# A change to a kernel

A Trainium2 kernel in raw Bass. Each change is traced through the code before it is run; then its result is given, and at the end why.

## The inputs

From the reference program:

~~~python
D_MODEL = 1024
BATCH = 1
SEQ = 256
DEPTH = 2
N_MIXERS = 2
N_LRU_LAYERS = (DEPTH + 1) // 2
N_POOL_LAYERS = DEPTH // 2
D_FF = 11 * D_MODEL // 4
D_RNN = 5 * D_MODEL // 4
LRU_HEADS = 16
LRU_HEAD_DIM = D_RNN // LRU_HEADS
CONV_WIDTH = 4
LRU_C = 8.0
POOL_WINDOWS = (2, 4, 8, 16)
POOL_GROUPS = len(POOL_WINDOWS)
POOL_GROUP_DIM = D_MODEL // POOL_GROUPS
PLE_DIM = 256
RMS_EPS = 1e-6
DA_HEADS = 4
DA_QK_DIM = 64
DA_V_DIM = 2 * DA_QK_DIM
DA_QK_WIDTH = DA_HEADS * 2 * DA_QK_DIM
DA_WIDTH = DA_HEADS * DA_V_DIM
ROPE_THETA = 500000.0
ROT_DIM = DA_QK_DIM // 4
Q_BLOCK = 128
HG_HEADS = 4
HG_K_DIM = 128
HG_V_DIM = 128
HG_K_WIDTH = HG_HEADS * HG_K_DIM
HG_V_WIDTH = HG_HEADS * HG_V_DIM
HG_CHUNK = 64
FFN_HIDDEN = -(-8 * D_MODEL // (3 * 256)) * 256
NORM_EPS = 1e-6
IN_SIZES = (DA_QK_WIDTH, DA_QK_WIDTH, DA_WIDTH,
            HG_K_WIDTH, HG_K_WIDTH, HG_K_WIDTH, HG_V_WIDTH, HG_V_WIDTH,
            D_MODEL, D_MODEL)
IN_WIDTH = sum(IN_SIZES)
def setup_inputs(seed=0):
    out = dict(first_inputs(seed))
    for name, value in second_inputs(seed + 1).items():
        if name != "x":
            out[name + "_2"] = value
    return out
def setup_inputs(seed=0):
    import zlib
    import numpy as np
    out = dict(_drawn_inputs(seed))
    spreads = {}
    factors = {'lru_b_a': 24.319,
     'lru_b_x': 8.0,
     'da_norm_2': 4.692,
     'hg_norm_2': 7.232,
     'ffn_norm_2': 2.906,
     'final_norm_2': 8.271}
    for name, (base, spread) in spreads.items():
        noise = np.random.default_rng([zlib.crc32(name.encode()), seed]).standard_normal(out[name].shape)
        drawn = base * np.exp(spread * noise) if base else spread * noise
        out[name] = __import__('jax').numpy.asarray(drawn.astype(out[name].dtype))
    for name, factor in factors.items():
        out[name] = (out[name] * factor).astype(out[name].dtype)
    return out
~~~

## The kernel

This version passes the check below. Parts that the changes do not touch are left out, as marked.

~~~python
from contextlib import ExitStack
import numpy as np
import concourse.bass as bass
from concourse import mybir
F32 = mybir.dt.float32
F32R = mybir.dt.float32r
I32 = mybir.dt.int32
U8 = mybir.dt.uint8
ALU = mybir.AluOpType
ACT = mybir.ActivationFunctionType
AX_X = mybir.AxisListType.X
P = 128
S = 256
# ... lines 14 to 17 left out
R = 1280
RT = R // P
HD = 80
GT = 5
EPS = 1e-6
BW = 2048
FC = 256
# ... lines 25 to 27 left out
AHEAD = 2
HEADS = 4
LEVELS = (128, 64, 32, 16, 8, 4, 2, 1)
POOL_WINDOWS = (2, 4, 8, 16)
ROT = 8
TWO_PI = 6.283185307179586
PI_HI, PI_MID = 6.28125, 0.0019350051879882812
PI_LO = TWO_PI - PI_HI - PI_MID
ROUND = 12582912.0
LAM_INIT = [0.8 - 0.6 * float(np.exp(-0.3 * l)) for l in range(2)]
XN = 0
SIL, PROD = 2048, 3072
GATE_L, UP_L, UP = 0, 512, 1024
SIG = 2048
PTOK = 8192
EARLY = 8192, 10240
L_R = 0
L_XB = 2560
L_XC = L_XB + RT * (S + 3) + 2
L_GELU = L_XC + RT * S
L_IG = L_GELU + RT * S
BAND = L_IG + RT * S
POOL_M, POOL_B, POOL_S = 4096, 6144, 7168
Z, Q_B, V_B, A_QK, A_V, G_B, GATE_A, GATE_B = 2048, 4096, 5120, 6144, 8192, 9216, 10240, 12288
LOGF, TMP, KK = 14336, 16384, 18432
NRM_DA, NRM_HG, LAM = 20480, 20992, 21504
ATT = 21760
PROB, W_ATT, W_T = A_QK, A_QK + 1024, A_QK + 1536
K_SUM = GATE_A
QK_T = GATE_B
SQUARES, TURNER = 22016, 22528
SCRATCH = 22784
assert BAND + 2 * 2 * GT * 384 <= SCRATCH
def head_pieces():
    out = []
    for head in range(8):
        row = 0
        while row < HD:
            at = head * HD + row
            n = min(HD - row, P - at % P)
            out.append((head, row, at // P, at % P, n))
            row += n
    return out
def build(nc, a, out):
    ctx = ExitStack()
    def sb(name, shape, dt=F32):
        return ctx.enter_context(nc.sbuf_tensor(name, shape, dt))
    def sem(name):
        return ctx.enter_context(nc.semaphore(name))
    with ctx:
        raw = sb("raw", [P, RAW, BW])
        hi = sb("hi", [P, RING, BW], F32R)
        lo = sb("lo", [P, RING, BW], F32R)
        h = sb("h", [P, T, D])
        xT = sb("xT", [P, RT, 2, S], F32R)
# ... lines 83 to 89 left out
        scr = sb("scr", [P, SCRATCH])
        stat = sb("stat", [P, 132])
        rrow = sb("rrow", [P, S])
        conv_w = sb("conv_w", [P, 4, RT])
        lru_c = sb("lru_c", [P, 4, RT])
        cpos = sb("cpos", [P, 6, RT])
# ... lines 96 to 101 left out
        psA = ctx.enter_context(nc.psum_tensor("psA", [P, 4, 512], F32))
        psD = ctx.enter_context(nc.psum_tensor("psD", [P, 4, 512], F32))
        def view(at, *shape):
            n = int(np.prod(shape))
            v = scr[:, at:at + n]
            names = "abcd"[:len(shape)]
            if len(shape) == 1:
                return v
            return v.rearrange(f"p ({' '.join(names)}) -> p {' '.join(names)}", **dict(zip(names[1:], shape[1:])))
        xn = view(XN, T, D)
        tmp_att = view(PROB, T * 512)
        level_words = view(POOL_M, len(LEVELS), P).bitcast(I32)
        turner = view(TURNER, T, P)
        squares = view(SQUARES, 512).bitcast(mybir.dt.bfloat16).rearrange("p (c d) -> p c d", c=2)
        sil, prod = view(SIL, 2, 2 * S), view(PROD, 2, 2 * S)
        gate_l, up_l, up = view(GATE_L, 2, S), view(UP_L, 2, S), view(UP, 2, 2, S)
        raw_landed = [sem(f"raw_landed{i}") for i in range(RAW)]
        hi_ready, lo_ready, block_used = sem("hi_ready"), sem("lo_ready"), sem("block_used")
        x_loaded = [sem(f"x_loaded{i}") for i in range(2 * T)]
        first_landed, early_landed = sem("first_landed"), [sem(f"early_landed{i}") for i in range(2)]
        consts_loaded, gain_loaded = sem("consts_loaded"), sem("gain_loaded")
        band_zeroed, band_loaded = sem("band_zeroed"), sem("band_loaded")
        p_loaded, pool_loaded, mix_loaded = sem("p_loaded"), sem("pool_loaded"), sem("mix_loaded")
        param_loaded, param_turned = sem("param_loaded"), sem("param_turned")
        ident_loaded, first_gain_loaded, gains_loaded, gains_turned, gains_ready = sem("ident_loaded"), sem("first_gain_loaded"), sem("gains_loaded"), sem("gains_turned"), sem("gains_ready")
        h_ready, ssq_ready, mean_ready, rms_ready = sem("h_ready"), sem("ssq_ready"), sem("mean_ready"), sem("rms_ready")
        hg_ready, turner_ready = sem("hg_ready"), sem("turner_ready")
        rstd_ready, row_done, row_ready, z_ready = sem("rstd_ready"), sem("row_done"), sem("row_ready"), sem("z_ready")
        ssq2_ready, sum2_ready, rms2_ready = sem("ssq2_ready"), sem("sum2_ready"), sem("rms2_ready")
        query_evac = sem("query_evac")
        gate_l_ready, up_l_ready, gate_summed, up_summed = sem("gate_l_ready"), sem("up_l_ready"), sem("gate_summed"), sem("up_summed")
        first_hi, first_lo = sem("first_hi"), sem("first_lo")
        turned, xTh_ready, xT_ready = sem("turned"), sem("xTh_ready"), sem("xT_ready")
        silu_ready, prod_ready = sem("silu_ready"), sem("prod_ready")
        prod_hi_ready, prod_lo_ready = sem("prod_hi_ready"), sem("prod_lo_ready")
        dve_step, act_step = sem("dve_step"), sem("act_step")
        eps_ready, cpos_exp, cpos_ready = sem("eps_ready"), sem("cpos_exp"), sem("cpos_ready")
        xb_ready, xc_ready, gates_done, gates_ready = sem("xb_ready"), sem("xc_ready"), sem("gates_done"), sem("gates_ready")
        tanh_ready, decay_ready, mult_ready = sem("tanh_ready"), sem("decay_ready"), sem("mult_ready")
        gate_in, rows_biased = sem("gate_in"), sem("rows_biased")
        gelu_ready, y_ready, sig_ready = sem("gelu_ready"), sem("y_ready"), sem("sig_ready")
        angles_ready, rope_ready = sem("angles_ready"), sem("rope_ready")
        proj_evac, forget_evac, forget_abs = sem("proj_evac"), sem("forget_evac"), sem("forget_abs")
# ... lines 145 to 159 left out
        def columns(w, c, n=FC):
# ... lines 161 to 183 left out
        BLOCKS = {"norm": 0, "renorm": 0, "rescale": 0, "ffn": 3 * CH, "lru": 2 * R // FC + R // (2 * P), "pool": 1, "ple": KT // 2 + 1,
# ... lines 185 to 196 left out
        gain_rows = scr[0:KT, POOL_B:POOL_B + P], scr[0:(len(gains) - 1) * KT, POOL_S:POOL_S + P]
        NPAR = 8 * RT + 4 * HEADS
        param_rows = scr[0:NPAR, POOL_B + P:POOL_B + 2 * P]
        gain_cols = slice(0, 1), slice(1, len(gains))
# ... lines 201 to 203 left out
        NP, NL = len(PROJ), len(LEVELS)
# ... lines 205 to 213 left out
        def _(sp):
# ... lines 215 to 230 left out
            for stage, nxt in zip(plan, plan[1:] + [("end",)]):
# ... lines 232 to 249 left out
                if kind == "lru":
                    w_in = a["lru_w_in"][0]
                    half = R // FC
                    srcs = [columns(w_in, half + c) for c in range(half)] + [columns(w_in, c) for c in range(half)]
                    srcs += [rows(a["lru_w_out"][0], c) for c in range(R // (2 * P))]
                if kind == "pool":
                    src = a["pool_w"][0].rearrange("g (k p) d -> p (g k) d", p=P)
                    srcs = [src]
                if kind == "ple":
                    srcs = [rows(a["ple_w_proj"][stage[2]], 0)] + [rows(a["ple_w_gate"][stage[2]], c) for c in range(KT // 2)]
                if kind == "mix":
                    l = stage[1]
                    srcs = [columns(a["w_in_2"][l], c) for c, _ in PROJ[:QUERY]]
                    srcs += [half_rows(a["w_in_2"][l], PROJ[i - i % 2][0], i % 2) for i in range(QUERY, NP)]
                    srcs += [rows(a["w_a_2"][l], c) for c in range(2)] + [rows(a["w_b_2"][l], c) for c in range(2)]
                    srcs += [rows(a["w_o_2"][l], c) for c in range(4)]
                for src in srcs:
                    load(n, n, src)
                    n += 1
            assert n == TOTAL
            sp.wait_ge(row_scaled, 2)
            sp.dma_start(out[0, 0:P, :], h[:, 0, :]).then_inc(stored, 16)
            sp.wait_ge(row_scaled, 3)
            sp.dma_start(out[0, P:2 * P, 512:D], h[:, 1, 512:D]).then_inc(stored, 16)
            sp.wait_ge(stored, 16 * 3)
        @block.gpsimd
        def _(pool):
            band = view(BAND, 2, 2, GT, 384)
            pool.memset(scr[:, BAND:BAND + 2 * 2 * GT * 384], 0.0).then_inc(band_zeroed, 1)
            pool.dma_start(param_rows[0:4 * RT, :], a["lru_conv_w"][0].rearrange("k (f p) -> (k f) p", p=P)).then_inc(param_loaded, 16)
            for i, v in enumerate((a["lru_conv_b"], a["lru_b_a"], a["lru_b_x"], a["lru_a_param"])):
                pool.dma_start(param_rows[(4 + i) * RT:(5 + i) * RT, :], v[0].rearrange("(f p) -> f p", p=P)).then_inc(param_loaded, 16)
            for l in range(2):
                for e in range(2):
                    at = 8 * RT + (2 * l + e) * HEADS
                    pool.dma_start(param_rows[at:at + HEADS, :], a["hg_lb_logits_2"][e, l, :].rearrange("(f p) -> f p", p=P)).then_inc(param_loaded, 16)
            for i, g in enumerate(gains[1:]):
                pool.dma_start(gain_rows[1][i * KT:(i + 1) * KT, :], g.rearrange("(k p) -> k p", p=P)).then_inc(gains_loaded, 16)
            for t_, src in ((level_words, a["c_level"]), (rope_in[:], a["c_freq"]),
                            (pos_i[:], a["positions_2"].rearrange("b (t p) -> p (b t)", p=P))):
                pool.dma_start(t_, src, allow_slow_non_contiguous=True).then_inc(consts_loaded, 16)
            pool.wait_ge(band_zeroed, 1)
            pool.wait_ge(hi_ready, RAW + 2)
            for m, w in enumerate((a["lru_w_a"][0], a["lru_w_x"][0])):
                for head, row, tile, part, cnt in head_pieces():
                    col = head * HD - (tile - 1) * P
                    for g in range(2):
                        pool.dma_start(band[part:part + cnt, m, g, tile, col:col + HD],
                                       w[8 * g + head, row:row + cnt, :]).then_inc(band_loaded, 16)
            if row_gains:
                pool.dma_start(gain[:], row_gains[0].rearrange("(o d) -> o d", o=1).broadcast_to([P, D])).then_inc(gain_loaded, 16)
            rescaled = updates = 0
            for stage, nxt in zip(plan, plan[1:] + [("end",)]):
                kind = stage[0]
                if kind == "renorm":
                    pool.wait_ge(gain_loaded, 16 * (rescaled + 1))
                    for i, (t, c) in enumerate(BY_COLUMNS):
                        pool.wait_ge(h_ready, 2 * T * updates + i + 1)
                        cs = slice(512 * c, 512 * (c + 1))
                        pool.tensor_tensor(xn[:, t, cs], h[:, t, cs], gain[:, cs], ALU.mult).then_inc(hg_ready, 1)
                    rescaled += 1
                    if rescaled < len(row_gains):
                        pool.wait_ge(hg_ready, 2 * T * rescaled)
                        pool.dma_start(gain[:], row_gains[rescaled].rearrange("(o d) -> o d", o=1).broadcast_to([P, D])).then_inc(gain_loaded, 16)
                if kind == "pool":
                    pool.wait_ge(pool_loaded, 48)
                    pool.tensor_tensor(view(POOL_B, D), view(POOL_B, D), view(POOL_S, D), ALU.mult).then_inc(rows_biased, 1)
                if kind in ("ffn", "lru", "pool", "ple", "mix", "renorm", "rescale"):
                    updates += 1
                if kind == "lru":
# ... lines 320 to 333 left out
        def rows_of(ps, t, c, k0=0, k1=4):
            return (ps[:, 0:P * (k1 - k0)].rearrange("p (k s) -> p k s", k=k1 - k0),
                    (slice(4 * c + k0, 4 * c + k1), slice(t * P, (t + 1) * P)))
# ... lines 337 to 341 left out
        pool_pieces = [(psA[:, q, :].rearrange("p (k s) -> p k s", k=2), (slice(2 * q, 2 * q + 2), slice(0, S))) for q in range(4)]
        def ple_piece():
            return psA[:, 1, :].rearrange("p (k s) -> p k s", k=2), (slice(8, 10), slice(0, S))
        rec_pieces = [(psD[:, c, :].rearrange("p (k s) -> p k s", k=2), (slice(4 + 2 * c, 6 + 2 * c), slice(0, S))) for c in range(2)]
# ... lines 346 to 348 left out
        half_of = (slice(0, 512), slice(512, D))
        col = lambda c: stat[:, c:c + 1]
# ... lines 351 to 355 left out
        def _(act):
# ... lines 357 to 376 left out
            def split_first():
                cs = slice(BW // 2, BW)
# ... lines 379 to 400 left out
            def norm_rows(parts, n_next, early=None):
# ... lines 402 to 416 left out
                for part in parts[3:]:
                    piece(*part, nth=st["gain"])
                st["gain"] += 1
            def norm_stats(late=False):
                k = st["norm"]
                st["norm"] = k + 1
                act.activation(col(SPARE), eps[:, 1:2], ACT.Sqrt)
                for t in range(T):
                    for c in range(2):
# ... lines 426 to 429 left out
                        act.activation(squares[:, c, :], h[:, t, half_of[c]], ACT.Square, accum_out=col(SSQ + 2 * t + c)).then_inc(ssq_ready, 1)
                        if c == 0:
                            act.wait_ge(ssq_ready, 2 * T * k + 2 * t + 1)
                            act.activation(col(MEAN_A + t), col(SSQ + 2 * t), ACT.Identity, bias=eps[:, 0:1], scale=1.0 / D).then_inc(mean_ready, 1)
                    act.wait_ge(ssq_ready, 2 * T * k + 2 * t + 2)
                    act.wait_ge(mean_ready, T * k + t + 1)
                    act.activation(col(ROOT + t), col(SSQ + 2 * t + 1), ACT.Sqrt, bias=col(MEAN_A + t), scale=1.0 / D).then_inc(rms_ready, 1)
                if late:
                    st["rstd"] += 1
                if late and st["renorm"]:
                    st["renorm"] = 0
                    act.wait_ge(hg_ready, 2 * T)
                    for t, c in BY_ROWS:
                        if (t, c) == (1, 0):
                            act.wait_ge(ssq2_ready, 2)
                        act.activation(squares[:, c, :], xn[:, t, half_of[c]], ACT.Square, accum_out=col(SSQ2 + 2 * t + c)).then_inc(ssq2_ready, 1)
# ... lines 446 to 450 left out
            act.activation(col(SPARE), eps[:, 1:2], ACT.Copy)
            n = 0
            def constants(part):
                if part == 0:
                    act.wait_ge(cpos_exp, 1)
                    act.activation(cpos[:, 1, :], cpos[:, 0, :], ACT.Exp, scale=-1.0).then_inc(cpos_exp, 1)
                if part == 1:
# ... lines 458 to 460 left out
                if part == 2:
                    act.wait_ge(lb_in, 1)
                    act.activation(lbt[:, 6, :, :], lbt[:, 2, :, :], ACT.Sigmoid, scale=-1.0).then_inc(lb_out, 1)
                if part == 3:
                    act.activation(lbt[:, 4, :, :], lbt[:, 3, :, :], ACT.Exp, scale=-1.0).then_inc(lb_out, 1)
                if part == 4:
                    act.wait_ge(lb_out, 2)
                    act.activation(lbt[:, 5, :, :], lbt[:, 4, :, :], ACT.Ln, bias=eps[:, 1:2]).then_inc(lb_out, 1)
            for stage, nxt in zip(plan, plan[1:] + [("end",)]):
# ... lines 470 to 475 left out
                if kind == "rescale":
# ... lines 477 to 479 left out
                    act.activation(xn[:, 1, half_of[0]], xn[:, 1, half_of[0]], ACT.Copy, scale=col(RSTD + 1)).then_inc(last_scaled, 1)
# ... lines 481 to 483 left out
                if kind == "pool":
                    norm_stats()
                    split_through(n + 1)
                    for part in pool_pieces:
                        piece(*part, nth=st["gain"])
# ... lines 489 to 492 left out
                if kind == "ffn":
# ... lines 494 to 516 left out
                    act.activation(col(SPARE), eps[:, 1:2], ACT.Silu)
# ... lines 518 to 527 left out
                    if st["ffn"] == 0:
                        constants(0)
                        act.activation(col(SPARE), eps[:, 1:2], ACT.Silu)
# ... lines 531 to 541 left out
                    n += 3 * (CH - 3)
                    st["split"] += 3 * (CH - 3)
                    for b in range(4):
                        if b < 3:
                            split_to(n)
                        if b == 0:
                            gate_half(n + 1)
                        if b == 1:
                            silu(c0 + CH - 1, CH - 1)
                            up_half(n + 1)
                        if b == 2:
                            prod_high(c0 + CH - 1, CH - 1)
                        if b == 2 and nxt[0] == "ple":
                            piece(*ple_piece())
                        n += 1
                    st["ffn"] += 1
                    st["rows"] += 3
                    st["updates"] += 1
                if kind == "lru":
                    half = R // FC
                    gelu = view(L_GELU, RT, S)
                    r, ig, th = view(L_R, RT, S), view(L_IG, RT, S), view(L_XB, RT, S)
                    def recurrent_gates(g):
                        for ft in range(g * GT, (g + 1) * GT):
                            act.wait_ge(gates_done, ft + 1)
                            act.activation(r[:, ft, :], psD[:, ft % 4, 0:S], ACT.Sigmoid, bias=lru_c[:, 1, ft:ft + 1]).then_inc(gates_ready, 1)
                            act.activation(ig[:, ft, :], psD[:, ft % 4, S:2 * S], ACT.Sigmoid, bias=lru_c[:, 2, ft:ft + 1]).then_inc(gates_ready, 1)
                    def half_tanh(g):
                        act.wait_ge(cpos_ready, 2)
                        act.wait_ge(gates_ready, 2 * GT * (g + 1))
                        for ft in range(g * GT, (g + 1) * GT):
                            act.activation(th[:, ft, :], r[:, ft, :], ACT.Tanh, scale=cpos[:, 4, ft:ft + 1]).then_inc(tanh_ready, 1)
                    def recurrent_decay(g):
                        act.wait_ge(tanh_ready, GT * (g + 1))
                        for ft in range(g * GT, (g + 1) * GT):
                            act.activation(r[:, ft, :], r[:, ft, :], ACT.Exp, scale=cpos[:, 5, ft:ft + 1]).then_inc(decay_ready, 1)
                        v = th[:, g * GT:(g + 1) * GT, :]
                        act.activation(v, v, ACT.Sqrt).then_inc(mult_ready, 1)
                    def gelus(ft0, ft1):
                        v = gelu[:, ft0:ft1, :]
                        act.wait_ge(gate_in, ft1 // 2)
                        act.activation(v, v, ACT.Gelu_apprx_tanh).then_inc(gelu_ready, 1)
                    for i in range(2 * half):
                        split_to(n)
                        if i == 0:
                            norm_stats(late=True)
                        if i == half + 2:
                            half_tanh(1)
                        if i == half + 3:
                            recurrent_decay(1)
                        n += 1
                        if i == half:
                            recurrent_gates(0)
                            half_tanh(0)
                        if i == half + 1:
                            recurrent_decay(0)
                            gelus(0, 4)
                            recurrent_gates(1)
                        if i == half + 2:
                            for c in range(2):
                                act.wait_ge(y_ready, c + 1)
                                piece(view(L_XC, RT, S)[:, 2 * c:2 * c + 2, :], c, turns=False)
                    gelus(4, RT)
                    split_to(n)
                    act.wait_ge(block_used, n)
                    for c in range(2, RT // 2):
                        act.wait_ge(y_ready, c + 1)
                        piece(view(L_XC, RT, S)[:, 2 * c:2 * c + 2, :], (slice(2 * c, 2 * c + 2), slice(0, S)), turns=False)
                    for i in range(R // (2 * P)):
                        if i < R // (2 * P) - 1:
                            split_to(n)
                        n += 1
                    st["rows"] += 3
                    st["updates"] += 1
                if kind == "ple":
# ... lines 617 to 623 left out
                    act.activation(col(SPARE), eps[:, 1:2], ACT.Sigmoid)
# ... lines 625 to 627 left out
                    def gate(t, c, n=n, rows_=st["rows"], rstd=st["rstd"]):
# ... lines 629 to 631 left out
                        else:
                            act.wait_ge(rows_done, rows_ - 3 + 2 * c + t + 1)
                        act.activation(view(SIG, T, D)[:, t, half_of[c]], psD[:, 2 * t + c, :], ACT.Sigmoid, scale=col(RSTD + t)).then_inc(sig_ready, 1)
                    st["gate"] = gate
                    st["updates"] += 1
                if kind == "mix":
# ... lines 638 to 641 left out
                    near, cross = view(XN, 8, P), view(XN + 1024, 8, P)
# ... lines 643 to 649 left out
                    def soft(d):
                        act.wait_ge(forget_abs, FORGET * l + 2 * (d + 1))
                        exponential(slice(d * HS, (d + 1) * HS))
                        if not l and d:
                            constants(3)
                        logarithm(slice(d * HS, (d + 1) * HS))
                        if not l and d:
                            constants(4)
                    def complement(d):
                        ds = slice(d * HS, (d + 1) * HS)
# ... lines 660 to 678 left out
                    def take(i):
                        act.wait_ge(pair_done, (NL + 1) * l + i + 2)
                        act.activation(near if i < 0 else cross, pairs, ACT.Copy).then_inc(pair_taken, 1)
# ... lines 682 to 696 left out
                    for i, (c, first) in enumerate(PROJ):
# ... lines 698 to 730 left out
                        if i == 5 and l:
                            act.wait_ge(gap_ready, 2)
                            exponential(slice(0, 2 * HS))
                        if i == 6 and l:
                            logarithm(slice(0, 2 * HS))
# ... lines 736 to 739 left out
                        if i >= QUERY and i % 2:
                            act.wait_ge(rstd_ready, st["rstd"])
                            at, wide, fn = {AQ: (A_QK, 512, ACT.Copy), AK: (A_QK + 1024, 512, ACT.Copy), AV: (A_V, 512, ACT.Copy),
                                            IB: (V_B, 512, ACT.Copy), GB_: (G_B, 512, ACT.Tanh),
                                            16: (GATE_A, D, ACT.Tanh), 20: (GATE_B, D, ACT.Tanh)}[first]
                            j = (c - first) // 2
                            to = view(at, T, wide)[:, :, 512 * j:512 * (j + 1)]
                            for t in range(T):
# ... lines 748 to 751 left out
                                act.activation(to[:, t, :], psA[:, t, :], fn, scale=col((FACTOR if fn == ACT.Tanh else RSTD) + t)).then_inc(proj_evac, 1)
# ... lines 753 to 757 left out
                    for part in att_pieces:
                        piece(*part)
# ... lines 760 to 764 left out
                    for part in rec_pieces:
                        piece(*part)
                    n += 4
                    split_through(n)
                    for part in merge_pieces[:3]:
                        piece(*part)
# ... lines 771 to 779 left out
        def _(dve):
# ... lines 781 to 795 left out
            def split_first(c):
                cs = slice(c * BW // 2, (c + 1) * BW // 2)
# ... lines 798 to 800 left out
            def first_high():
                cs = slice(0, BW // 2)
# ... lines 803 to 837 left out
            def root(t):
# ... lines 839 to 841 left out
                step(dve.tensor_scalar(col(MEAN + t), col(SSQ + 2 * t + 1), 1.0 / D, col(MEAN_A + t), ALU.mult, ALU.add))
                dve.wait_ge(rms_ready, T * k + t + 1)
                step(dve.reciprocal(col(INV + t), col(ROOT + t)))
                settle()
                step(dve.scalar_tensor_tensor(col(STEP + t), col(INV + t), col(MEAN + t), col(INV + t), ALU.mult, ALU.mult))
                step(dve.tensor_scalar(col(NEG + t), col(INV + t), -0.5, None, ALU.mult))
                settle()
                step(dve.scalar_tensor_tensor(col(RSTD + t), col(STEP + t), -3.0, col(NEG + t), ALU.add, ALU.mult))
                settle()
            def norm_pieces_of(parts, early=None):
# ... lines 852 to 872 left out
                for part in parts[4 if early else 3:]:
                    piece(*part, nth=st["gain"])
# ... lines 875 to 902 left out
            def rescale_rows():
                for t, c in BY_ROWS:
                    dve.tensor_scalar(h[:, t, half_of[c]], xn[:, t, half_of[c]], col(RSTD1 + t), None, ALU.mult).then_inc(h_ready, 1)
# ... lines 906 to 926 left out
            def diagonal_of(t):
                dve.wait_ge(ident_loaded, 16)
                return dve.tensor_scalar(turner[:, t, :], ident[:], col(RSTD + t), None, ALU.mult)
# ... lines 930 to 942 left out
            def head_norm(src, nth, root_ready, nrm, factor, to):
# ... lines 944 to 949 left out
                rows_ = to.rearrange("p (t f) -> p t f", t=T)
                gains_ = scr[:, nrm:nrm + 512].unsqueeze(1).broadcast_to([P, T, 512])
                return dve.scalar_tensor_tensor(rows_, rows_, factor, gains_, ALU.mult, ALU.mult)
# ... lines 953 to 955 left out
            def constants(part):
                if part == 0:
                    dve.wait_ge(param_turned, 1)
                    step(dve.tensor_copy(span(lru_c), psD[:, 2, 4 * RT:8 * RT]))
                    step(dve.tensor_copy(span(conv_w), psD[:, 2, 0:4 * RT]))
                    step(dve.tensor_copy(lbt[:, 0:2].rearrange("p a b c -> p (a b c)"), psD[:, 2, 8 * RT:NPAR]))
                    settle()
                    dve.scalar_tensor_tensor(cpos[:, 0, :], lru_c[:, 3, :], -1.0, lru_c[:, 3, :], ALU.mult, ALU.max).then_inc(cpos_exp, 1)
                if part == 1:
# ... lines 965 to 990 left out
                if part == 2:
# ... lines 992 to 1018 left out
                if part == 3:
# ... lines 1020 to 1027 left out
            def loaded(t, c):
                dve.wait_ge(x_loaded[2 * c + t], 16)
                return dve.memset(col(SPARE + 1 + 2 * t + c), 0.0)
            st["update"] = loaded
            n = 0
            for stage, nxt in zip(plan, plan[1:] + [("end",)]):
# ... lines 1034 to 1040 left out
                if kind == "rescale":
# ... lines 1042 to 1052 left out
                    def rescaled(t, c):
                        return dve.scalar_tensor_tensor(h[:, t, half_of[c]], h[:, t, half_of[c]], col(RSTD + t), gain[:, half_of[c]], ALU.mult, ALU.mult)
# ... lines 1055 to 1062 left out
                if kind == "pool":
                    windows = view(POOL_M, T, 4, S)
                    def windows_of(t):
# ... lines 1066 to 1068 left out
                        return dve.tensor_scalar(v, v, col(RSTD + t), None, ALU.mult)
# ... lines 1070 to 1085 left out
                    for part in pool_pieces:
                        piece(*part, nth=st["gain"])
# ... lines 1088 to 1096 left out
                if kind == "ffn":
# ... lines 1098 to 1171 left out
                    def fed_forward(t, c, n=n, columns=by_columns(nxt)):
                        summed(t, c, n, columns)
                        return dve.scalar_tensor_tensor(h[:, t, half_of[c]], psD[:, 2 * t + c, :], col(FACTOR + t), h[:, t, half_of[c]], ALU.mult, ALU.add)
# ... lines 1175 to 1177 left out
                if kind == "lru":
                    half = R // FC
                    xb, xc = view(L_XB, RT, S + 3), view(L_XC, RT, S)
                    r, ig, th = view(L_R, RT, S), view(L_IG, RT, S), view(L_XB, RT, S)
                    gelu = view(L_GELU, RT, S)
# ... lines 1183 to 1187 left out
                    def rows_in(i):
                        ps, row = by_row(psA[:, i % 4, :])
                        if i < half:
                            dve.tensor_tensor(xb[:, 2 * i:2 * i + 2, 3:S + 3], ps, row, ALU.mult).then_inc(xb_ready, 1)
                        else:
                            i2 = 2 * (i - half)
                            dve.tensor_tensor(gelu[:, i2:i2 + 2, :], ps, row, ALU.mult).then_inc(gate_in, 1)
                    def convolve(i):
                        dve.wait_ge(xb_ready, i + 1)
                        fts = (2 * i, 2 * i + 1)
                        for ft in fts:
                            step(dve.tensor_scalar(xc[:, ft, :], xb[:, ft, 0:S], conv_w[:, 0, ft:ft + 1], lru_c[:, 0, ft:ft + 1], ALU.mult, ALU.add))
                        for k in range(1, 4):
                            settle()
                            for ft in fts:
                                ins = dve.scalar_tensor_tensor(xc[:, ft, :], xb[:, ft, k:k + S], conv_w[:, k, ft:ft + 1], xc[:, ft, :], ALU.mult, ALU.add)
                                if k < 3:
                                    step(ins)
                                else:
                                    ins.then_inc(xc_ready, 1)
                    def recur(g):
                        gs = slice(g * GT, (g + 1) * GT)
                        dve.wait_ge(gates_ready, 2 * GT * (g + 1))
                        step(dve.tensor_tensor(ig[:, gs, :], ig[:, gs, :], xc[:, gs, :], ALU.mult))
                        dve.wait_ge(decay_ready, GT * (g + 1))
# ... lines 1213 to 1216 left out
                        if g == 1:
                            split_to(n + 1)
                            dve.wait_ge(block_used, n + 2)
                            rows_in(2 * half - 1)
                        settle()
                        for ft in range(g * GT, (g + 1) * GT):
                            step(dve.tensor_tensor_scan(ig[:, ft, :], r[:, ft, :], ig[:, ft, :], 0.0, ALU.mult, ALU.add))
                        settle()
                    def outputs(c0, c1):
                        for c in range(c0, c1):
                            fts = slice(2 * c, 2 * c + 2)
                            dve.tensor_tensor(xc[:, fts, :], ig[:, fts, :], gelu[:, fts, :], ALU.mult).then_inc(y_ready, 1)
                    for i in range(2 * half):
# ... lines 1230 to 1236 left out
                        if 1 <= i < 2 * half - 1:
                            evacuate(i)
                        if 1 <= i < half:
                            convolve(i)
                        if i == half + 1:
# ... lines 1242 to 1244 left out
                        if i == half + 2:
                            for c in range(2):
                                piece(xc[:, 2 * c:2 * c + 2, :], c)
                        if i == half + 3:
# ... lines 1249 to 1251 left out
                    outputs(2, RT // 2)
                    for c in range(2, RT // 2):
                        piece(xc[:, 2 * c:2 * c + 2, :], (slice(2 * c, 2 * c + 2), slice(0, S)))
                    split_to(n)
                    for i in range(R // (2 * P)):
                        if i < R // (2 * P) - 1:
# ... lines 1258 to 1281 left out
                if kind == "mix":
# ... lines 1283 to 1289 left out
                    def take_forget(i):
                        dve.wait_ge(block_used, n)
                        ds = slice(512 * i, 512 * (i + 1))
                        ps, row = by_row(psA[:, proj_bank(i), :])
                        dve.tensor_tensor(z2[:, ds].rearrange("p (f s) -> p f s", s=S), ps, row, ALU.mult).then_inc(forget_evac, 1)
                    def magnitude(i):
                        ds = slice(512 * i, 512 * (i + 1))
# ... lines 1297 to 1302 left out
                    def log_sigmoid(d):
                        ds = slice(d * HS, (d + 1) * HS)
# ... lines 1305 to 1315 left out
                    def sums(d):
                        dve.wait_ge(kk_ready, 2 * l + d + 1)
                        settle()
                        way = slice(None, None, -1 if d else 1)
                        for c in range(2 * HEADS):
                            f = slice(d * HS + c * P, d * HS + (c + 1) * P)
# ... lines 1322 to 1402 left out
                    for i, (c, first) in enumerate(PROJ):
# ... lines 1404 to 1473 left out
                    for part in att_pieces:
                        piece(*part)
# ... lines 1476 to 1481 left out
                    for part in rec_pieces:
                        piece(*part)
# ... lines 1484 to 1513 left out
        def _(pe):
            st = {"norm": 0, "piece": 0, "ffn": 0, "updates": 0, "row": 0, "turns": None, "turn_late": False}
            def features(n_at, n, to, fresh=False):
                w_hi = hi[:, n % RING, :].rearrange("p (k f) -> p k f", f=FC)
                w_lo = lo[:, n % RING, :].rearrange("p (k f) -> p k f", f=FC)
                def high(f, k0, k1, begin=True):
                    for k in range(k0, k1):
# ... lines 1521 to 1523 left out
                def low(f, k0, k1, begin=False):
                    for k in range(k0, k1):
# ... lines 1526 to 1561 left out
            def feature_pairs(n_at, n, bank, fresh=False, between=None):
                w_hi = hi[:, n % RING, :].rearrange("p (k f) -> p k f", f=FC)
                w_lo = lo[:, n % RING, :].rearrange("p (k f) -> p k f", f=FC)
                def high(f, k0, k1, begin=True):
                    for k in range(k0, k1):
                        if k == 0 and not begin:
                            for e in range(2):
                                pe.matmul(psA[:, bank + f, e * S:(e + 1) * S], w_hi[:, k, f * P:(f + 1) * P], xT[:, k, e, :], start=False, stop=False)
                            continue
                        pe.matmul(psA[:, bank + f, :], w_hi[:, k, f * P:(f + 1) * P], xT[:, k].rearrange("p e s -> p (e s)"),
                                  start=(k == 0), stop=False)
                def low(f, k0, k1, begin=False):
                    for k in range(k0, k1):
                        last = pe.matmul(psA[:, bank + f, 0:S], w_lo[:, k, f * P:(f + 1) * P], xTh[:, k, :],
# ... lines 1576 to 1602 left out
                elif fresh:
                    pe.wait_ge(first_hi, 1)
                    xTh_pieces(2)
                    for e in range(2):
                        if e:
                            xT_pieces(2)
                        for f in range(2):
                            if e and f:
                                st["turns"](3)
                            for k in range(4):
                                pe.matmul(psA[:, bank + f, e * S:(e + 1) * S], w_hi[:, k, f * P:(f + 1) * P], xT[:, k, e, :],
# ... lines 1614 to 1617 left out
                    for k0, k1 in ((4, 6), (6, 8)):
                        xT_pieces(1 if k0 == 6 else 2)
                        pe.wait_ge(hi_ready, 1)
                        high(0, k0, k1)
                        high(1, k0, k1)
                        pe.wait_ge(lo_ready, 1)
                        low(0, k0, k1)
                        last = low(1, k0, k1)
# ... lines 1626 to 1664 left out
            def share(n, x_hi, x_lo, to, t, cs, first, final, terms=(0, 1, 2)):
                w_hi = hi[:, n % RING, :].rearrange("p (k f) -> p k f", f=D)
                w_lo = lo[:, n % RING, :].rearrange("p (k f) -> p k f", f=D)
                ts = slice(t * P, (t + 1) * P)
                for c in cs:
                    for k in range(2):
                        for e in terms:
                            x, w = ((x_hi, w_hi), (x_lo, w_hi), (x_hi, w_lo))[e]
                            last = pe.matmul(to[:, 2 * t + c, :], x[:, k, ts], w[:, k, half_of[c]],
                                             start=(first and k == 0 and e == 0), stop=(final and k == 1 and e == 2))
                return last
            def contract(n_at, n, x_hi, x_lo, to, first=False, final=False):
                pe.wait_ge(hi_ready, n_at)
                for t in range(T):
                    share(n, x_hi, x_lo, to, t, (0, 1), first, False, (0, 1))
# ... lines 1680 to 1683 left out
            def contract_last(n, x, y, to, first=False, y_ready_at=None, nxt=None, late=False, between=None):
                if nxt and by_columns(nxt):
                    st["turns"] = turns_of(nxt, 2 * T * (st["updates"] + 1))
                    if late:
                        pe.wait_ge(hi_ready, n + 1)
                        for t, c in ((0, 0), (1, 0), (0, 1)):
                            share(n, *x, to, t, (c,), first, False, (0, 1))
# ... lines 1691 to 1693 left out
                    else:
                        contract(n + 1, n, *x, to, first)
# ... lines 1696 to 1700 left out
                    if late:
                        share(n, *x, to, 1, (1,), first, False).then_inc(block_used, 1)
# ... lines 1703 to 1712 left out
                share(n, *x, to, 0, (0, 1), first, False)
                share(n, *x, to, 1, (0,), first, False)
# ... lines 1715 to 1719 left out
                share(n, *x, to, 1, (1,), first, False).then_inc(block_used, 1)
# ... lines 1721 to 1730 left out
            def turn(to, rows_, k, t):
                return pe.transpose(to, rows_[:, t, k * P:(k + 1) * P], ident[:])
            def turns_of(nxt, ready):
                parts = ple_pieces if nxt[0] == "ple" else first_pieces if ready is None else norm_pieces
                def turns(i):
# ... lines 1736 to 1739 left out
                    for ps, (ks, ts) in parts[i:] if i == 3 else parts[i:i + 1]:
                        for k in range(ks.start, ks.stop):
                            last = turn(ps[:, k - ks.start, :], h, k, ts.start // P)
# ... lines 1743 to 1764 left out
            for stage, nxt in zip(plan, plan[1:] + [("end",)]):
# ... lines 1766 to 1805 left out
                if kind == "ffn":
                    c0 = st["ffn"] * CH
                    def down(n_at, n, c_at, c, first=False):
                        pe.wait_ge(prod_lo_ready, c_at)
                        contract(n_at, n, prod_hi[:, c % 2], prod_lo[:, c % 2], psD, first)
# ... lines 1811 to 1828 left out
                    down(n + 5, n + 4, c0 + 1, 0, first=True)
                    n += 5
                    with pe.Fori(0, (CH - 3) // 2) as j:
                        for e in range(2):
                            gates(6 * j + (n + 3 * e + 1), n + 3 * e, 2 * j + (c0 + e + 2))
                            ups(6 * j + (n + 3 * e + 2), n + 3 * e + 1, 2 * j + (c0 + e + 2))
                            down(6 * j + (n + 3 * e + 3), n + 3 * e + 2, 2 * j + (c0 + e + 2), 1 + e)
                    n += 3 * (CH - 3)
                    gates(n + 1, n, c0 + CH - 1)
                    ups(n + 2, n + 1, c0 + CH - 1)
                    pe.wait_ge(prod_lo_ready, c0 + CH - 1)
                    if nxt[0] == "ple":
                        pe.wait_ge(gate_summed, c0 + CH)
                        pe.wait_ge(p_loaded, 16 * (nxt[2] + 1))
                        for t in range(T):
                            for k in range(2):
                                last = turn(psA[:, 1, k * S + t * P:k * S + (t + 1) * P], view(PTOK, T, S), k, t)
                        last.then_inc(turned, 1)
                    x, y = ((prod_hi[:, c % 2], prod_lo[:, c % 2]) for c in (CH - 2, CH - 1))
                    contract_last(n + 2, x, y, psD, y_ready_at=c0 + CH, nxt=nxt)
                    n += 4
                    st["ffn"] += 1
# ... lines 1851 to 1867 stand in the diff
                            pe.wait_ge(xb_ready, i - 3)
                        elif i >= 4 + half:
                            pe.wait_ge(gate_in, i - 3 - half)
                        features(n + 1, n, psA[:, i % 4, :], fresh=(i == 0))
                        n += 1
                        if i == 1:
# ... lines 1874 to 1882 stand in the diff
                        contract(n + 1, n, *y, psD, first=(i == 0))
                        n += 1
                    xT_pieces(2)
                    contract_last(n, *ys[-2:], psD, nxt=nxt)
                    n += 2
                if kind == "ple":
                    xT_pieces(1)
                    pe.wait_ge(lo_ready, n + 1)
                    share(n, *xT_rows(KT), psA, 0, (0, 1), True, True)
                    st["turns"](3)
                    share(n, *xT_rows(KT), psA, 1, (0, 1), True, True).then_inc(block_used, 1)
                    n += 1
                    xT_pieces(4)
                    contract(n + 1, n, *xT_rows(0), psD, first=True)
                    n += 1
                    for i in range(1, KT // 2 - 2):
                        contract(n + 1, n, *xT_rows(2 * i), psD)
                        n += 1
                    contract_last(n, xT_rows(KT - 4), xT_rows(KT - 2), psD, nxt=nxt, late=True)
                    n += 2
                if kind == "mix":
# ... lines 1904 to 1906 left out
                    near, cross = view(XN, 8, P), view(XN + 1024, 8, P)
                    qkT, w_att, wT = view(QK_T, 2, HEADS, S), view(W_ATT, 2, S), view(W_T, 2, T, P)
                    def pair(i):
                        k0 = (NL + 1) * l
                        pe.wait_ge(scaled_ready, k0 + i + 2)
                        if i < 0:
                            pe.wait_ge(query_evac, 2 * l + 2)
                        if i >= 0:
                            pe.wait_ge(pair_taken, k0 + i + 1)
# ... lines 1916 to 1931 left out
                    def scores(u):
# ... lines 1933 to 1936 left out
                        for e in range(2):
                            cs = slice(64 * e, 64 * e + 64)
# ... lines 1939 to 1964 left out
                    for i, (c, first) in enumerate(PROJ):
                        if i in (4, 5):
                            pe.wait_ge(forget_evac, FORGET * l + i - 3)
                        if first in (FF, FB, QB):
# ... lines 1969 to 1999 left out
                    for t in range(T):
                        for hh in range(HEADS):
                            to = psD[:, t, hh * P:(hh + 1) * P]
                            pe.matmul(to, near[:, 2 * hh + t, :], v_b[:, t, hh * P:(hh + 1) * P], start=True, stop=False)
                            last = pe.matmul(to, cross[:, 2 * hh + 1 - t, :], v_b[:, 1 - t, hh * P:(hh + 1) * P], start=False, stop=True)
# ... lines 2005 to 2007 left out
                    contract(n + 1, n, prod_hi[:, 0], prod_lo[:, 0], psA, first=True)
# ... lines 2009 to 2012 left out
                    for ps, (ks, _) in rec_pieces:
                        for t in range(T):
                            for k in range(2):
                                last = turn(ps[:, k, t * P:(t + 1) * P], view(LOGF, T, 512), ks.start - 4 + k, t)
# ... lines 2017 to 2020 left out
                    def turn_merged(i):
                        ps, (ks, _) = merge_pieces[i]
                        pe.wait_ge(merged, 2 * T * l + i + 1)
                        for k in range(ks.start, ks.stop):
                            last = turn(ps[:, k - ks.start, :], xn, k, i // 2)
                        last.then_inc(turned, 1)
                    contract_last(n, xT_rows(4), xT_rows(6), psD, first=True, between=lambda: turn_merged(0))
# ... lines 2028 to 2044 left out
            assert n == TOTAL
# ... lines 2046 to 2078 left out
~~~

## The check

Each version is built for the chip and then run in the instruction-level simulator with its race detector on. The run must end, and the outputs must be finite and agree with the reference within bounds. A version can fail by a data race, a semaphore race, a deadlock, NaN or inf, wrong values, a read of memory that it has not written, or a refusal by the build. The simulator fills memory that was never written with NaN and refuses most reads of bytes that still belong to an earlier tile.

## Change 1, to the kernel above

~~~diff
--- before.py
+++ after.py
@@ -1851,17 +1851,27 @@
                 if kind == "lru":
                     half = R // FC
                     band, xc = view(BAND, 2, 2, GT, 384), view(L_XC, RT, S)
-                    def recurrent_gates(g):
+                    def shared_rows(k, m):
+                        if k == m:
+                            return slice(0, P)
+                        first = max(k, m) * P // HD * HD - k * P
+                        if k < m:
+                            assert first >= P // 2
+                            return slice(P // 2, P)
+                        assert first + HD <= P // 2
+                        return slice(0, P // 2)
+                    def recurrent_gates(g, ms):
                         pe.wait_ge(xc_ready, GT * (g + 1))
-                        for m in range(GT):
+                        for m in ms:
                             ft = g * GT + m
                             if ft >= 4:
                                 pe.wait_ge(gates_ready, 2 * (ft - 3))
                             for e in range(2):
                                 ks = [k for k in (m - 1, m, m + 1) if 0 <= k < GT]
                                 for k in ks:
-                                    last = pe.matmul(psD[:, ft % 4, e * S:(e + 1) * S], band[:, e, g, k, (m - k + 1) * P:(m - k + 2) * P],
-                                                     xc[:, g * GT + k, :], start=(k == ks[0]), stop=(k == ks[-1]))
+                                    rows_ = shared_rows(k, m)
+                                    last = pe.matmul(psD[:, ft % 4, e * S:(e + 1) * S], band[rows_, e, g, k, (m - k + 1) * P:(m - k + 2) * P],
+                                                     xc[rows_, g * GT + k, :], start=(k == ks[0]), stop=(k == ks[-1]))
                             last.then_inc(gates_done, 1)
                     for i in range(2 * half):
                         if 4 <= i < 4 + half:
@@ -1874,9 +1884,11 @@
                             row_of_scales()
                         if i == half:
                             pe.wait_ge(band_loaded, 16 * 2 * 2 * len(head_pieces()))
-                            recurrent_gates(0)
+                            recurrent_gates(0, range(GT))
                         if i == half + 1:
-                            recurrent_gates(1)
+                            recurrent_gates(1, range(GT - 1))
+                        if i == half + 2:
+                            recurrent_gates(1, (GT - 1,))
                     ys = [(prod_hi[:, c], prod_lo[:, c]) for c in range(2)] + [xT_rows(2 * c) for c in range(2, RT // 2)]
                     for i, y in enumerate(ys[:-2]):
                         xT_pieces(1)
~~~

### Trace

1. The diff has three places.
 - Hunk 1 adds `shared_rows(k, m)`, gives `recurrent_gates` a list `ms`, and slices the partitions of `band` and `xc` for the gate matmuls. The outputs stay in psD bank `ft % 4`, columns `e*S:(e+1)*S`.
 - Hunk 2a calls group 0 with `range(GT)` and group 1 with `range(GT - 1)` at `half + 1`.
 - Hunk 2b moves group 1, m = 4 (ft = 9, bank 1) behind the features call of `i == half + 2`.

2. Do the asserts hold? `max(k, m) * P // HD * HD` groups left to right.
 - For k < m: m=1 gives 80-0=80; m=2 gives 240-128=112; m=3 gives 320-256=64; m=4 gives 480-384=96. All are at least 64.
 - For k > m, first + 80 is: k=1, -48+80=32; k=2, -16+80=64; k=3, -64+80=16; k=4, -32+80=48. All are at most 64.
 The build passes both asserts.

3. Are only zero products dropped? The band is zeroed by `pool.memset(...)`, and only `head_pieces()` rows are loaded. For k = 0, m = 1, only head 1 (rows 80 to 127 of tile 0) reaches columns of tile 1, and 64:128 covers it. For k = 2, m = 1, head 3 has rows 240 to 319, so tile 2 rows 0 to 63, exactly covered by 0:64. For k = 3, m = 2, head 4 (320 to 399) gives rows 0 to 15. No nonzero product is lost.

4. Are the operands legal? Both operands take the same partitions, starting at 0 or 64, with 64 rows. The output starts at partition 0 with 128 rows and 256 fp32 columns. The Trainium skill's TensorE page allows row tiles starting at 0/32/64/96 when they match the operands' start. `scores` already has `cs = slice(64 * e, 64 * e + 64)`, though its matmuls are left out. No refusal follows from these shapes.

5. Accumulation flags: for m = 1, e = 0, k = 0 has `start=True`, k = 1 has neither flag, and k = 2 has `stop=True`. All three write the same 128 partitions and 256 columns. The e = 1 start clears bits of the whole bank, but e = 0 has already issued its last add. In queue order the sums are correct.

6. Does queue order suffice for this new shape? The instruction order for m = 1 (ft = 1, bank 1) is:
 - e=0: k=0 rows 64:128, k=1 rows 0:128, k=2 rows 0:64;
 - e=1: k=0 rows 64:128, k=1 rows 0:128, k=2 rows 0:64.
 The e=0, k=2 matmul is immediately followed by the e=1, k=0 matmul. The first uses the upper 64-row tile of the array, the second the lower, both in 64-row mode. The first writes `psD[:, 1, 0:256]`, the second `psD[:, 1, 256:512]`: one bank and all four quadrants.

7. What separates these two? The only semaphore in the loop is `last.then_inc(gates_done, 1)` after both e, and the PE wait `gates_ready` stands before the e loop. Nothing lies between. The Trainium skill's PSUM page says different row tiles cannot access one PSUM bank at the same time, that software must synchronise them, and that such writes raise a collision at four or more fp32 columns. Disjoint columns do not help there; here there are 256.

8. Could the in-order completion of matmuls close it? The skill's TensorE page says matmuls start and end in program order, but also that matmuls in distinct row groups run concurrently, starting about 4 ns apart. Ordered ends do not keep two 256-column streams apart. The old code used all 128 rows each time, so no two matmuls were in distinct row groups.

9. Other trips. m = 0 has ks (0, 1): full, then 0:64, with e = 1 starting on full rows. m = 4 has ks (3, 4): 64:128, then full. Between m values the banks change. The adjacent pair therefore occurs for m = 1, 2, 3 in both groups; first at ft = 1. This is an open fault.

10. Does moving ft = 9 deadlock? Activation at `i == half + 1` runs `recurrent_gates(1)`, waiting for `gates_done` 10, before reaching the split of iteration 7. PE must now finish features(7) first. Is block 7's high part split by then? The body of `split_to` is left out. The tail loop calls it only for `i < R // (2 * P) - 1`, yet block 14 is consumed, so a call at n must cover block n+1. The Activation call at i = 6 therefore covers block 7.

11. Vector side: `recur(1)` waits for `gates_ready` 20 and its printed follow-on `rows_in(2 * half - 1)` places it near i = 8. Its exact call sits in left-out lines. PE features(7) needs `xb_ready` 4, from rows 3, long done. `gates_ready` for ft = 9 is 12, met by ft 0 to 5, which Activation takes without needing ft = 9. No cycle shows.

12. Are the late operands still intact? m = 4 of group 1 reads `xc` tiles 8 and 9. `outputs(0, 2)` writes tiles 0 to 3; `outputs(2, RT // 2)` follows group 1's `gates_ready` wait. Tile `th` for group 1 follows `gates_ready` 20. Features(7) writes psA bank 3 while the gates use psD bank 1. The later psD contractions need high blocks that Activation splits after taking ft = 9. These accesses stay ordered.

13. Weighing: values, asserts, waits and the move all close. What remains is the adjacent pair at m = 1 to 3, two row tiles writing one psD bank with nothing between. It is met first in group 0 at ft = 1. Whether the race detector treats them as unordered is the remaining doubt. The forecast is a conflict on the PSUM bank.

Verdict before the run: it fails with a data race (chance of passing: 42 in 100).

### Result

The version failed with a data race.

~~~text
PsumBankConflict: PSUM bank conflict (core 0): PE WRITE(psD) and the earlier PE WRITE(psD) both use PSUM bank 5, partitions 0-31, and nothing orders them: the earlier instruction is PE instruction #1323 and engine PE is only synchronized with PE instructions through #1174. PSUM collision: two Tensor Engine matmuls from different row tiles (stationary operands at SBUF partitions 64 and 0, tiling mode 64x128) write the same PSUM bank quadrant (partitions 0-127 and 0-127) without ordering. The PE array runs different row tiles of one tiling mode concurrently; on trn2 this is NRT error 1004 (PSUM_COLLISION) at 4 or more fp32 columns per matmul and silently wrong sums at 1-2 columns.
Prior Instruction I-6306 :  PE Matmult out=[dt.float32@psD_set+512:[[2048, 128], [1, 256]]] in=[dt.float32@scr_set+1463328:[[22784, 64], [1, 256]], dt.float32@scr_set+1471264:[[22784, 64], [1, 128]]] start_tensor_calc=True stop_tensor_calc=False tile_size=(64, 128) tile_position=(64, 0) 
Current Instruction I-6308 :  PE Matmult out=[dt.float32@psD_set+512:[[2048, 128], [1, 256]]] in=[dt.float32@scr_set+5664:[[22784, 64], [1, 256]], dt.float32@scr_set+13600:[[22784, 64], [1, 128]]] start_tensor_calc=False stop_tensor_calc=True tile_size=(64, 128) tile_position=(0, 0) 
~~~

## Trying a fix

Steps 6 and 7 found the fault; the message names an earlier pair. I-6306 and I-6308 are `e` = 0's k = 0 (partition 64) and k = 2 (partition 0) at m = 1; the full-row k = 1 between orders nothing for the detector. Each unsynchronised visit to a bank needs one half-row tile at most.

~~~diff
--- before.py
+++ after.py
@@ -1853,5 +1853,5 @@
                     band, xc = view(BAND, 2, 2, GT, 384), view(L_XC, RT, S)
                     def shared_rows(k, m):
-                        if k == m:
+                        if k == m or k < m < GT - 1:
                             return slice(0, P)
                         first = max(k, m) * P // HD * HD - k * P
~~~

Trips m = 0 to 3 now use full rows and 0:64 only, and m = 4 full rows and 64:128. A bank changes halves only behind `gates_ready`: 2 for ft = 4, 10 for ft = 8, 12 for ft = 9. The added rows meet zeros in `band`. The main risk is a hidden fault in the moved ft = 9, whose surrounding splits are partly left out; the printed waits close, so passing is likely. Chance of passing: 86 in 100.

The patched version passed the check.

The pass confirms that one half-row tile per bank visit removes the conflict; the patched version was not run on a chip. The patch cures the fault. It gives up part of the change: three of the eight neighbour pairs, k < m at m = 1 to 3, are back on 128 rows. The moved ft = 9 passed with it, although no run tested the move alone. No other printed place needs mending.

## Why change 1 failed

The deciding rule stands in the message and in the Trainium skill's PSUM page: different row tiles of one tiling mode may not write one PSUM bank × quadrant at the same time, and software has to order them. Queue order is not enough.

Before the change, every gate matmul used all 128 partitions, so there was only one row tile.

A chip would likely be harmed: the pair of step 6 is issued back to back, with 256 columns each.

The trace in hindsight. The forecast was right. Steps 6 and 7 decided it, with the row-tile rule and the absence of a wait.

Step 13 is false in "What remains is the adjacent pair": the checker stopped earlier, inside e = 0, at two matmuls on the same columns with a full-height one between. Step 5 looked at exactly these three matmuls, but only at flags.

The result settles the doubt of step 13: the detector does treat different row tiles of one tiling mode that write one PSUM bank quadrant as unordered, though they are on one queue. Steps 10 and 11 rested on left-out bodies (`split_to`, the call of `recur(1)`), and step 4 leaned on left-out matmuls of `scores`. The failing run stopped before it could test the moved ft = 9. The patched version keeps that move and passed, which agrees with the finding of steps 10 to 12 that it neither deadlocks nor races.

To carry over. When matmuls are cut to partition slices in different row tiles (here 64 rows starting at 0 and 64), check every pair that writes one quadrant of one PSUM bank with no wait between them, within an accumulation group and across groups. Program order on the Tensor Engine does not keep different row tiles of one tiling mode apart.
